# A change to a kernel

A Trainium2 kernel in Tile for eight cores. Each change is traced through the code before it is run; then its result is given, and at the end why.

## The inputs

From the reference program:

~~~python
D_MODEL = 2048
BATCH = 1
SEQ = 256
DEPTH = 1
CHUNK = 64
N_BRANCH = 4
BRANCH_WIDTH = D_MODEL // 2
POOL_WIDTH = BRANCH_WIDTH
POOL_WINDOWS = (2, 4, 8, 16)
POOL_GROUP = POOL_WIDTH // len(POOL_WINDOWS)
SSD_INNER = BRANCH_WIDTH
SSD_HEADDIM = 64
SSD_HEADS = SSD_INNER // SSD_HEADDIM
SSD_STATE = 128
SSD_GROUPS = 4
SSD_HPG = SSD_HEADS // SSD_GROUPS
SSD_CONV = 4
SSD_CONV_DIM = SSD_INNER + 2 * SSD_GROUPS * SSD_STATE
SSD_NORM_GROUPS = SSD_GROUPS
HGRN_KDIM = 128
HGRN_HEADS = BRANCH_WIDTH // HGRN_KDIM
HGRN_VDIM = BRANCH_WIDTH // HGRN_HEADS
HGRN_KEY_WIDTH = HGRN_HEADS * HGRN_KDIM
HGRN_VAL_WIDTH = HGRN_HEADS * HGRN_VDIM
MEM_TOKENS = 256
MEM_HEADS = 4
MEM_WIDTH = BRANCH_WIDTH
MEM_HEAD_DIM = MEM_WIDTH // MEM_HEADS
IN_SPLITS = (POOL_WIDTH, SSD_INNER, SSD_CONV_DIM, SSD_HEADS,
             HGRN_KEY_WIDTH, HGRN_KEY_WIDTH, HGRN_VAL_WIDTH, HGRN_VAL_WIDTH,
             MEM_WIDTH, N_BRANCH * D_MODEL)
IN_COLS = sum(IN_SPLITS)
N_EXPERTS = 64
~~~

The reference program's inputs, by name, type and shape, before any split over the cores:

~~~text
x: bfloat16 [1, 256, 2048]
mem: bfloat16 [1, 256, 2048]
w_in: bfloat16 [1, 2048, 17424]
conv_w: bfloat16 [1, 4, 2048]
conv_b: bfloat16 [1, 2048]
dt_bias: bfloat16 [1, 16]
a_log: bfloat16 [1, 16]
d_skip: bfloat16 [1, 16]
ssd_norm: bfloat16 [1, 1024]
pool_w: bfloat16 [1, 4, 256, 256]
pool_scale: bfloat16 [1, 1024]
hgrn_lb: bfloat16 [1, 1024]
hgrn_norm: bfloat16 [1, 128]
w_mem_kv: bfloat16 [1, 2048, 2048]
w_branch: bfloat16 [1, 4, 1024, 2048]
w_o: bfloat16 [1, 2048, 2048]
ln1_g: bfloat16 [1, 2048]
ln1_b: bfloat16 [1, 2048]
w_router: bfloat16 [1, 2048, 64]
router_bias: bfloat16 [1, 64]
w_exp_gate: bfloat16 [1, 64, 2048, 256]
w_exp_up: bfloat16 [1, 64, 2048, 256]
w_exp_down: bfloat16 [1, 64, 256, 2048]
w_sh_gate: bfloat16 [1, 2048, 256]
w_sh_up: bfloat16 [1, 2048, 256]
w_sh_down: bfloat16 [1, 256, 2048]
ln2_g: bfloat16 [1, 2048]
ln2_b: bfloat16 [1, 2048]
~~~

## The kernel

This version passes the check below. Parts that the changes do not touch are left out, as marked.

~~~python
import numpy as np
import concourse.bass as bass
from concourse import mybir
F32 = mybir.dt.float32
F16 = mybir.dt.float16
BF = mybir.dt.bfloat16
U8 = mybir.dt.uint8
ACT = mybir.ActivationFunctionType
ALU = mybir.AluOpType
AX = mybir.AxisListType
GROUPS = [list(range(8))]
CORES = ("core_a", "core_b", "hbm")
ALPHA = 2.0 ** 0.25
EPS = 1e-5
LEVELS = (128, 64, 32, 16, 8, 4)
CAP = 64
INFLIGHT = 2
def input_shard_spec():
    return {
        "w_branch": (None, None, None, CORES),
        "w_o": (None, CORES, None),
        "w_exp_gate": (None, CORES, None, None),
        "w_exp_up": (None, CORES, None, None),
        "w_exp_down": (None, CORES, None, None),
        "w_sh_gate": (None, None, CORES),
        "w_sh_up": (None, None, CORES),
        "w_sh_down": (None, CORES, None),
    }
def _bf16(a):
    import ml_dtypes
    return a.astype(ml_dtypes.bfloat16)
def _consts(nc):
    c = {}
    eye = np.eye(128, dtype=np.float32)
    c["idb"] = nc.inline_tensor(_bf16(eye), name="c_idb")
    c["idh"] = nc.inline_tensor(eye.astype(np.float16), name="c_idh")
    s = np.arange(128)[:, None]
    t = np.arange(128)[None, :]
    masks = []
    for m in LEVELS[1:]:
        same = (s // (2 * m)) == (t // (2 * m))
        masks.append(same & ((s // m) % 2 == 0) & ((t // m) % 2 == 1))
    masks.append(((s // 4) == (t // 4)) & (s <= t))
    mk = np.stack(masks, 1).astype(np.uint8)
# ... lines 45 to 52 left out
    st[:, 1, :] = 1.0
    c["strict"] = nc.inline_tensor(_bf16(st), name="c_strict")
    A = np.zeros((4, 128, 2, 256), np.float32)
    for gi, w in enumerate((2, 4, 8, 16)):
        M = np.zeros((256, 256), np.float32)
        for l in range(256):
            lo = max(l + 1 - w, 0)
            M[lo:l + 1, l] = 1.0 / (l + 1 - lo)
            M[l, l] -= 1.0
        A[gi] = M.reshape(2, 128, 256).transpose(1, 0, 2)
    c["poolA"] = nc.inline_tensor(A.astype(np.float16), name="c_poolA")
    io = np.broadcast_to(np.arange(CAP, dtype=np.float32)[None, :], (128, CAP)).copy()
    c["iota"] = nc.inline_tensor(io, name="c_iota")
    return c
def kernel(tc, ins, outs):
    nc = tc.nc
    C = _consts(nc)
    pid = nc.partition_id()
    V, S, G, T = nc.vector, nc.scalar, nc.gpsimd, nc.tensor
    out = outs[0][0]
    with tc.manual_schedule(engines={mybir.EngineType.PE}), tc.sbuf_pool(name="cst", bufs=1) as cp, tc.sbuf_pool(name="wts", bufs=12) as wp, \
            tc.sbuf_pool(name="act", bufs=1) as ap, \
            tc.psum_pool(name="pb", bufs=6) as pb, tc.psum_pool(name="pbig", bufs=2) as pbig:
        def bank(dt=F32, cols=512):
            return pb.tile([128, cols], dt, name="bank")
        def wslot():
            return wp.tile([128, 4160], BF, name="w")
        S.preload_act_table_set("natural_log_exp_and_others")
        big = []
        def after(a, b, sync=True):
            tc.add_manual_dep(a.ins, b.ins.name,
                              mybir.DependencyInfo(mybir.DependencyClass.Sync if sync else mybir.DependencyClass.NoSync,
                                                   mybir.DependencyReason.DATA), reason="order")
        def bigload(out_, in_):
            ins_ = nc.sync.dma_start(out=out_, in_=in_)
            if len(big) >= INFLIGHT:
                after(ins_, big[-INFLIGHT])
            big.append(ins_)
            return ins_
        def load3(src, a, tag=None):
            w = wslot() if tag is None else ap.tile([128, 4096], BF, name="wx", tag=tag)
            v = w[:, 0:4096].rearrange("p (a c) -> p a c", a=a)
            bigload(v, src)
            return v
        zb = cp.tile([128, 128], BF, name="zb")
        V.memset(zb[:], 0.0)
        ZR = zb[:].unsqueeze(1).broadcast_to([128, 4, 128])
        def warm(n):
            jk = pbig.tile([128, 512], F32, name="py")
            for i in range(n):
                T.matmul(jk[:], zb[:], ZR, start=True, stop=True)
        idb = cp.tile([128, 128], BF, name="idb")
        nc.scalar.dma_start(out=idb[:], in_=C["idb"][:])
        x_sb = wslot()[:, 0:4096].rearrange("p (t d) -> p t d", t=2)
        xr = ins["x"][0].rearrange("(t p) d -> p t d", p=128)
        for h in range(2):
            bigload(x_sb[:, :, h * 1024:(h + 1) * 1024], xr[:, :, h * 1024:(h + 1) * 1024])
        w_in = ins["w_in"][0]
        wir = w_in.rearrange("(k p) c -> p k c", p=128)
        col0 = pid * 1024 + (pid // 4) * 16
        wA = []
        for i in range(4):
            w = wslot()
            wv = w[:].rearrange("p (k c) -> p k c", k=4)
            if i == 0:
                for hk in range(2):
                    bigload(wv[:, 2 * hk:2 * hk + 2], wir[:, 2 * hk:2 * hk + 2, bass.ds(col0, 1040)])
            else:
                bigload(wv, wir[:, i * 4:(i + 1) * 4, bass.ds(col0, 1040)])
            wA.append(wv)
        m_sb = wslot()[:, 0:4096].rearrange("p (t d) -> p t d", t=2)
        bigload(m_sb, ins["mem"][0].rearrange("(t p) d -> p t d", p=128))
        head = pid // 2
        wkr = ins["w_mem_kv"][0].rearrange("(k p) c -> p k c", p=128)
        w_k = load3(wkr[:, :, bass.ds(head * 256, 256)], 16)
        n_wv = len(big)
        w_v = load3(wkr[:, :, bass.ds(head * 256 + 1024, 256)], 16)
        w_q = load3(wir[:, :, bass.ds(head * 256 + 8208, 256)], 16)
        n_g0 = len(big)
        w_g = [load3(wir[:, :, bass.ds(pid * 256 + 9232 + n * 2048, 256)], 16) for n in range(4)]
        wr = cp.tile([128, 16, 64], BF, name="wr")
        bigload(wr[:], ins["w_router"][0].rearrange("(k p) c -> p k c", p=128))
        pws = wslot()
        pwt = pws[:, 0:2048].rearrange("p (g j c) -> p g j c", g=4, j=2)
        bigload(pwt.rearrange("p g j c -> p (g j) c"), ins["pool_w"][0].rearrange("g (j p) c -> p (g j) c", p=128))
        wshg = pws[:, 2048:3072].rearrange("p (w k c) -> p w k c", w=2, k=16)
        bigload(wshg[:, 0], ins["w_sh_gate"][0].rearrange("(p k) c -> p k c", p=128))
        bigload(wshg[:, 1], ins["w_sh_up"][0].rearrange("(p k) c -> p k c", p=128))
        wsh = cp.tile([128, 2, 16, 32], BF, name="wsh")
        wbr = ins["w_branch"][0].rearrange("n (k p) c -> p (n k) c", p=128)
        n_wb = len(big)
        w_b = [None, load3(wbr[:, 16:32, :], 16)]
        w_b[0] = load3(wbr[:, 0:16, :], 16)
        w_o = load3(ins["w_o"][0].rearrange("(k p) c -> p k c", p=128), 2)
        def cload(name, shape, dt, src):
            t = cp.tile(shape, dt, name=name)
            G.dma_start(out=t[:], in_=src)
            return t
        prm = cp.tile([96, 128], BF, name="prm")
# ... lines 152 to 158 left out
        cwr = ins["conv_w"][0]
        G.dma_start(out=prm[80:84, :], in_=cwr[:, bass.ds(pid * 128, 128)])
        G.dma_start(out=prm[84:88, :], in_=cwr[:, bass.ds(pid * 128 + 1024, 128)])
        G.dma_start(out=prm[88:89, :], in_=ins["conv_b"][:, bass.ds(pid * 128, 128)])
        G.dma_start(out=prm[89:90, :], in_=ins["conv_b"][:, bass.ds(pid * 128 + 1024, 128)])
        G.dma_start(out=prm[90:91, :], in_=ins["hgrn_norm"][:, :])
        idh = cload("idh", [128, 128], F16, C["idh"][:])
        f32c = cload("f32c", [128, 3, 128], F32, C["f32c"][:])
        U32, ONE32, NEG = f32c[:, 0, :], f32c[:, 1, :], f32c[:, 2, :]
        masks = cload("masks", [128, 6, 128], U8, C["masks"][:])
        strict = cload("strict", [128, 2, 128], BF, C["strict"][:])
        poolA = cload("poolA", [128, 2, 256], F16, C["poolA"][bass.ds(head, 1)].rearrange("o p t c -> p (o t) c"))
        iota = cload("iota", [128, CAP], F32, C["iota"][:])
        hp = cp.tile([128, 3, 2], BF, name="hp")
        G.dma_start(out=hp[:, 0, :], in_=ins["dt_bias"][0, bass.ds(pid * 2, 2)].partition_broadcast(128))
        G.dma_start(out=hp[:, 1, :], in_=ins["a_log"][0, bass.ds(pid * 2, 2)].partition_broadcast(128))
        dsk = cp.tile([128, 1], BF, name="dsk")
        for h in range(2):
            G.dma_start(out=dsk[h * 64:(h + 1) * 64, :],
                        in_=ins["d_skip"][0, bass.ds(pid * 2 + h, 1)].partition_broadcast(64))
        rb = cp.tile([32, 64], BF, name="rb")
        G.dma_start(out=rb[:], in_=ins["router_bias"][0, :].partition_broadcast(32))
        eps = cp.tile([128, 1], F32, name="eps")
        V.memset(eps[:], EPS)
        one = cp.tile([128, 1], F32, name="one")
        V.memset(one[:], 1.0)
        xT = ap.tile([128, 16, 256], BF, name="xT", tag="B0")
        mT = ap.tile([128, 16, 256], BF, name="mT", tag="B1")
        def sigm(dst, src):
            S.activation(dst, src, ACT.Exp, scale=-1.0)
            S.activation(dst, dst, ACT.Ln, bias=one[0:dst.shape[0], 0:1])
            S.activation(dst, dst, ACT.Exp, scale=-1.0)
        def transpose_in(src, dst, nb=4):
            for q in range(4):
                ps = bank(BF, 1024)
                pv = ps[:].rearrange("p (k t) -> p k t", k=4)
                for k in range(4):
                    for t in range(2):
                        T.transpose(pv[:, k, t * 128:(t + 1) * 128], src[:, t, (q * 4 + k) * 128:(q * 4 + k + 1) * 128], idb[:])
                if q % 2 == 0:
                    V.tensor_copy(dst[:, q * 4:q * 4 + 4, :], pv)
                else:
                    S.copy(dst[:, q * 4:q * 4 + 4, :], pv)
        accs = [bank() for _ in range(4)]
        dtpt = pbig.tile([128, 512], F32, name="py")
        dtp = dtpt[:]
        for b in [x_[:] for x_ in accs] + [dtp]:
            T.matmul(b, zb[:], ZR, start=True, stop=False, skip_group_check=True)
        transpose_in(x_sb, xT, 1)
        a_src = ap.tile([128, 8, 264], F16, name="a_src", tag="AS")
        a_rx = ap.tile([128, 8, 264], F16, name="a_rx", tag="AR")
        for i in range(4):
            if i == 3:
                prp = pbig.tile([128, 1024], BF, name="py")
                T.transpose(prp[:, 0:96], prm[:], idb[0:96, 0:96])
                par = cp.tile([128, 96], F32, name="par")
                V.tensor_copy(par[:], prp[:, 0:96])
                PSC, L1G, L1B, L2G, L2B, SSN = par[:, 0:8], par[:, 8:24], par[:, 24:40], par[:, 40:56], par[:, 56:72], par[:, 72:80]
                CWX, CWB, CBX, CBB, HGN = par[:, 80:84], par[:, 84:88], par[:, 88:89], par[:, 89:90], par[:, 90:91]
                ncb = cp.tile([128, 2], F32, name="ncb")
                V.tensor_scalar(ncb[:], par[:, 88:90], -1.0, None, ALU.mult)
                dg = ap.tile([128, 2, 4, 128], BF, name="dg", tag="h1")
                for j in (4, 5, 6, 7, 0, 1, 2, 3):
                    V.tensor_scalar(dg[:, j // 4, j % 4, :], idb[:], par[:, 80 + j:81 + j], None, ALU.mult)
            for k in range(4):
                kt = i * 4 + k
                last = kt == 15
                for ct in range(8):
                    T.matmul(accs[ct // 2][:, (ct % 2) * 256:(ct % 2) * 256 + 256], wA[i][:, k, ct * 128:(ct + 1) * 128],
                             xT[:, kt, :], start=False, stop=last, skip_group_check=True)
                for t in range(2):
                    T.matmul(dtp[:, t * 16:(t + 1) * 16], xT[:, kt, t * 128:(t + 1) * 128], wA[i][:, k, 1024:1040],
                             start=False, stop=last, skip_group_check=True)
        for b in range(4):
            o = a_src[:, 2 * b:2 * b + 2, 0:256]
            i_ = accs[b][:].rearrange("p (s c) -> p s c", s=2)
            if b % 2 == 0:
                V.tensor_copy(o, i_)
            else:
                S.copy(o, i_)
        a_done = V.tensor_copy(a_src[:, :, 256:264].bitcast(F32).rearrange("p s (t h) -> p s t h", t=2),
                      dtp[:, 0:32].rearrange("p (t s h) -> p s t h", t=2, h=2))
        with tc.collective(replica_groups=GROUPS, shared_outs=[a_rx[:]], sems=1) as cc:
            n = cc.remote_dma_broadcast_einops(a_rx[:].bitcast(F32), a_src[:].bitcast(F32), remote_sem=cc.sems[0], rearrange="R p S f -> S p R f")
            cc.wait_inc(cc.sems[0], n, acquire=[a_rx[:]])
        after(big[n_wv], a_done)
        U_, Z_, XS_, BC_, Q_, F_, I_, GG_ = [a_rx[:, r, 0:256] for r in range(8)]
        dtr = a_rx[:, 3, 256:264].bitcast(F32).rearrange("p (t h) -> p t h", t=2)
        y03 = ap.tile([128, 2, 256], F16, name="y03")
        y12 = ap.tile([128, 2, 256], F16, name="y12")
        transpose_in(m_sb, mT)
        hpf = ap.tile([128, 2, 2], F32, name="hpf")
        V.tensor_copy(hpf[:], hp[:, 0:2, :])
        S.activation(hpf[:, 1, :], hpf[:, 1, :], ACT.Exp)
        dskf = ap.tile([128, 1], F32, name="dskf")
        V.tensor_copy(dskf[:], dsk[:])
        xh = ap.tile([128, 16, 128], BF, name="xh", tag="HW")
        V.tensor_copy(xh[:], xT[:, :, bass.ds((V.partition_id() % 2) * 128, 128)])
        kT = ap.tile([128, 2, 256], F16, name="kT", tag="KT")
        vm = ap.tile([128, 2, 256], F16, name="vm", tag="VM")
        qT = ap.tile([128, 2, 128], F16, name="qT", tag="qT")
        ps = bank()
        for c in range(2):
            for k in range(16):
                T.matmul(ps[:, c * 256:(c + 1) * 256], w_k[:, k, c * 128:(c + 1) * 128], mT[:, k, :], start=k == 0, stop=k == 15)
        S.copy(kT[:].rearrange("p c m -> p (c m)"), ps[:])
        cvb = []
        for j, src in ((1, BC_), (0, XS_)):
            ps = bank()
            for sh in range(4):
                T.matmul(ps[:, sh:256], dg[:, j, 3 - sh, :], src[:, 0:256 - sh], start=sh == 0, stop=sh == 3, skip_group_check=True)
            cvb.append(ps)
        cs = ap.tile([128, 2, 256], F32, name="cs", tag="EM")
        bch = ap.tile([128, 256], F16, name="bch", tag="bch")
        xsh = ap.tile([128, 256], F16, name="xsh")
        def conv_silu(j, dst):
            S.activation(cs[:, j, :], cvb[j][:, 0:256], ACT.Exp, scale=-1.0, bias=ncb[:, 1 - j:2 - j])
            S.activation(cs[:, j, :], cs[:, j, :], ACT.Ln, bias=one[:, 0:1])
            S.activation(cs[:, j, :], cs[:, j, :], ACT.Exp, scale=-1.0)
            return V.scalar_tensor_tensor(dst, cvb[j][:, 0:256], par[:, 89 - j:90 - j], cs[:, j, :], ALU.add, ALU.mult)
        bc_done = conv_silu(0, bch[:])
        after(big[n_g0 + 1], bc_done)
        bca = ap.tile([128, 8, 256], F16, name="bca", tag="BCA")
# ... lines 282 to 284 left out
        lf = ap.tile([128, 256], F32, name="lf", tag="LF")
        S.activation(lf[:], F_, ACT.Exp, scale=-1.0)
        S.activation(lf[:], lf[:], ACT.Ln, bias=one[:, 0:1])
        kf = ap.tile([128, 256], F32, name="kf", tag="kf")
        S.activation(kf[:], lf[:], ACT.Exp, scale=-1.0)
        bb = ap.tile([128, 256], F32, name="bb")
        V.tensor_tensor_scan(bb[:], one[:, 0:1].broadcast_to([128, 256]), lf[:], 0.0, ALU.mult, ALU.add)
        dt_ = ap.tile([128, 2, 2], F32, name="dt_")
        t1 = ap.tile([128, 2, 2], F32, name="t1")
        t2 = ap.tile([128, 2, 2], F32, name="t2")
# ... lines 295 to 300 left out
        ad = ap.tile([128, 2, 2], F32, name="ad")
        V.scalar_tensor_tensor(ad[:], dt_[:], -1.0, hpf[:, 1:2, :].broadcast_to([128, 2, 2]), ALU.mult, ALU.mult)
        adb = ap.tile([128, 2, 2, 128], F32, name="adb", tag="ADB")
        G.tensor_copy(adb[:].rearrange("p t h c -> p (t h) c"),
                      ad[:].rearrange("p t h -> p (t h)").unsqueeze(2).broadcast_to([128, 4, 128]))
        sg = ap.tile([128, 3, 256], F32, name="sg", tag="SG")
# ... lines 307 to 310 left out
        qf = ap.tile([128, 256], F32, name="qf", tag="qf")
        G.tensor_tensor(qf[:], Q_, sg[:, 1, :], ALU.mult)
        ee = ap.tile([128, 6, 256], F32, name="ee", tag="B4")
# ... lines 314 to 323 left out
        b4 = ap.tile([128, 256], F32, name="b4", tag="b4t")
        b4v = bb[:].rearrange("p (n m) -> p n m", m=4)
        V.tensor_tensor(b4[:].rearrange("p (n m) -> p n m", m=4), b4v, b4v[:, :, 0:1].broadcast_to([128, 64, 4]), ALU.subtract)
        e4 = ap.tile([128, 2, 256], F32, name="e4", tag="E4")
# ... lines 328 to 330 left out
        zs = ap.tile([128, 256], F32, name="zs", tag="zs")
        G.tensor_tensor(zs[:], Z_, sg[:, 0, :], ALU.mult)
        gs = ap.tile([128, 256], F32, name="gs", tag="gs")
        G.tensor_tensor(gs[:], GG_, sg[:, 2, :], ALU.mult)
        ps = bank(F16, 1024)
# ... lines 336 to 338 left out
        uv = ap.tile([128, 4, 128], F16, name="uv")
        V.tensor_copy(uv[:].rearrange("p c m -> p (c m)"), ps[:, 0:512])
        ps = bank()
# ... lines 342 to 345 left out
        ps = bank()
# ... lines 347 to 353 left out
        nacs = ap.tile([128, 2, 2], F32, name="nacs")
# ... lines 355 to 364 left out
        em = ap.tile([128, 2, 3, 128], F32, name="em", tag="EM")
# ... lines 366 to 371 left out
        xd = ap.tile([128, 2, 128], F16, name="xd")
# ... lines 373 to 376 left out
        ps = bank()
# ... lines 378 to 381 left out
        qk = ap.tile([128, 6, 256], F16, name="qk", tag="QK")
        for j, m in enumerate(LEVELS):
            def hv(a, s):
                return a.rearrange("p (n s m) -> p n s m", s=2, m=m)[:, :, s, :]
# ... lines 386 to 389 left out
        att = ap.tile([128, 3, 128], F16, name="att")
        G.memset(att[:], 0.0)
        gl = ap.tile([128, 8, 256], F16, name="gl", tag="B5")
        def gate_mm(n, d, ps):
            for k in range(16):
                T.matmul(ps[:, d * 256:(d + 1) * 256], w_g[n][:, k, d * 128:(d + 1) * 128], xT[:, k, :], start=k == 0, stop=k == 15)
        def gate_act(n, ps):
            gtmp = ap.tile([128, 512], F32, name="gtmp", tag="HW")
            S.activation(gtmp[:], ps[:], ACT.Exp, scale=-1.0)
            S.activation(gtmp[:], gtmp[:], ACT.Ln, bias=one[:, 0:1])
            S.activation(gl[:, 2 * n:2 * n + 2, :].rearrange("p d t -> p (d t)"), gtmp[:], ACT.Exp, scale=-1.0)
        gp0 = bank()
        gate_mm(0, 0, gp0)
        ps = bank()
        for c in range(2):
            T.matmul(ps[:, 0:256], qT[:, c, :], kT[:, c, :], start=c == 0, stop=c == 1)
        mx = ap.tile([128, 4], F32, name="mx")
        V.tensor_reduce(mx[:, 0:1], ps[:, 0:256], AX.X, ALU.max)
        V.tensor_scalar(mx[:, 1:2], mx[:, 0:1], -1.0 / 16.0, None, ALU.mult)
        pr = ap.tile([128, 256], F32, name="pr", tag="PRR")
        S.activation(pr[:], ps[:, 0:256], ACT.Exp, bias=mx[:, 1:2], scale=1.0 / 16.0, accum_out=mx[:, 2:3])
        V.reciprocal(mx[:, 3:4], mx[:, 2:3])
        prh = ap.tile([128, 256], F16, name="prh", tag="qT")
# ... lines 413 to 415 left out
        bT = ap.tile([128, 256], F16, name="bT")
        cT = ap.tile([128, 256], F16, name="cT")
# ... lines 418 to 423 left out
        mm = ap.tile([128, 2, 384], F16, name="mm", tag="PWX")
        for h in range(2):
            V.tensor_tensor(mm[:, h, :], em[:, h, :, :].rearrange("p b c -> p (b c)"), psg[:, 0:384], ALU.mult)
        def att_level(j):
            ph = bank()
            for t in range(2):
                cols = slice(t * 128, (t + 1) * 128)
                if j < 6:
                    T.matmul(ph[:, cols], qk[:, j, cols], qk[:, j, cols], start=True, stop=True)
                else:
                    T.matmul(ph[:, cols], e4[:, 1, cols], e4[:, 0, cols], start=True, stop=True)
            V.copy_predicated(att[:, 0:3:2, :], masks[:, j - 1:j, :].broadcast_to([128, 2, 128]),
                              ph[:, 0:256].rearrange("p (t c) -> p t c", t=2))
        ps = bank(F16, 1024)
        for c in range(2):
            T.transpose(ps[:, c * 128:(c + 1) * 128], prh[:, c * 128:(c + 1) * 128], idh[:])
        pT = ap.tile([128, 2, 128], F16, name="pT")
# ... lines 441 to 445 left out
        ps = bank()
# ... lines 447 to 450 left out
        ya = ap.tile([128, 8, 2, 256], F16, name="ya", tag="B2")
        yb = ap.tile([128, 8, 2, 256], F16, name="yb", tag="B3")
        def gather(dst, src):
            with tc.collective(replica_groups=GROUPS, shared_outs=[dst[:]], sems=1) as cc:
                n = cc.remote_dma_broadcast_einops(dst[:].rearrange("p r n t -> p r (n t)"), src[:].rearrange("p n t -> p (n t)"),
                                                   remote_sem=cc.sems[0], repeat="R p f -> S p R f")
                cc.wait_inc(cc.sems[0], n, acquire=[dst[:]])
# ... lines 458 to 460 left out
        for h, py in ((0, psy), (1, psy2)):
# ... lines 462 to 469 left out
        ysd = ap.tile([128, 256], F32, name="ysd", tag="xo")
        for h, py in ((0, psy), (1, psy2)):
# ... lines 472 to 478 left out
        osq = ap.tile([128, 256], F32, name="osq", tag="LF")
        S.activation(osq[:], po[:, 0:256], ACT.Square)
        V.tensor_tensor(y12[:, 0, :], ysd[:], zs[:], ALU.mult)
        og = ap.tile([128, 256], F32, name="og", tag="PRR")
# ... lines 483 to 487 left out
        rs = ap.tile([128, 256], F32, name="rs", tag="b4t")
# ... lines 489 to 499 left out
        xo = ap.tile([128, 16, 2, 16], BF, name="xo", tag="xo")
# ... lines 501 to 503 left out
        yp = ap.tile([128, 8, 256], F16, name="yp", tag="BCA")
# ... lines 505 to 512 left out
        mg = ap.tile([128, 2, 256], F32, name="mg", tag="ADB")
        mgh = ap.tile([128, 2, 256], F16, name="mgh", tag="KT")
        def yk(n, k):
            if n == 0:
                return yp[:, k, :]
            if n == 1:
                return yf[:, k, :]
            if n == 2:
                return yb[:, k, 1, :]
            h, c = k // 2, k % 2
            return ya[:, 2 * h:2 * h + 2, 1, c * 128:(c + 1) * 128]
        def branch(n, step):
# ... lines 525 to 532 left out
            else:
                tmp = ap.tile([128, 2, 256], F32, name="tmp", tag="E4")
                for d in range(2):
                    V.tensor_tensor(tmp[:, d], pv[:, d], gl[:, 2 * n + d, :], ALU.mult)
                    V.tensor_tensor((mgh if step == 3 else mg)[:, d], mg[:, d], tmp[:, d], ALU.add)
        branch(3, 0)
        yf = ap.tile([128, 8, 256], F16, name="yf", tag="SG")
        fac = ap.tile([128, 4, 256], F32, name="fac", tag="AS")
        sq32 = ap.tile([128, 8, 256], BF, name="sq32", tag="AR")
# ... lines 542 to 544 left out
        for g in range(0, 4, 2):
            ps = bank()
            for gg in range(2):
                for j in range(2):
                    T.matmul(ps[:, gg * 256:(gg + 1) * 256], strict[:, 1, :], sq32[:, 2 * (g + gg) + j, :], start=j == 0, stop=j == 1)
            fv = fac[:, g:g + 2, :].rearrange("p g t -> p (g t)")
            S.activation(fv, ps[:], ACT.Ln, scale=1.0 / 256.0, bias=eps[:, 0:1])
            S.activation(fv, fv, ACT.Exp, scale=-0.5)
            for r in range(2 * g, 2 * g + 4):
                if r % 4 == 3:
                    S.activation(yf[:, r, :], yb[:, r, 0, :], ACT.Copy, scale=SSN[:, r:r + 1])
                    G.tensor_tensor(yf[:, r, :], yf[:, r, :], fac[:, r // 2, :], ALU.mult)
                else:
                    V.scalar_tensor_tensor(yf[:, r, :], yb[:, r, 0, :], SSN[:, r:r + 1], fac[:, r // 2, :], ALU.mult, ALU.mult)
        branch(0, 2)
        branch(1, 3)
        part = ap.tile([128, 2, 8, 8, 32], F16, name="part", tag="B1")
        prx = ap.tile([128, 2, 8, 256], F16, name="prx", tag="B2")
        def evac_part(ps, d2, engine_v, part):
            for dd in range(2):
                o = part[:, d2 // 4, :, (d2 % 4) * 2 + dd, :].rearrange("p s (j q) -> p j s q", j=2)
                i_ = ps[:, dd * 256:(dd + 1) * 256].rearrange("p (j s q) -> p j s q", j=2, s=8)
                if engine_v:
                    h = V.tensor_copy(o, i_)
                else:
                    h = S.copy(o, i_)
            return h
        for d2 in range(8):
            ps = bank()
            for dd in range(2):
                dt0 = (d2 * 2 + dd) * 128
                for k in range(2):
                    T.matmul(ps[:, dd * 256:(dd + 1) * 256], w_o[:, k, dt0:dt0 + 128], mgh[:, k, :], start=k == 0, stop=k == 1)
            wo_done = evac_part(ps, d2, d2 % 2 == 0, part)
        warm(14)
        with tc.collective(replica_groups=GROUPS, shared_outs=[prx[:]], sems=2) as cc:
            ns = [cc.remote_dma_broadcast_einops(prx[:, q], part[:, q].rearrange("p s d t -> p s (d t)"), remote_sem=cc.sems[q],
                                                 rearrange="R p S f -> S p R f") for q in range(2)]
            for q in range(2):
                cc.wait_inc(cc.sems[q], ns[q], acquire=[prx[:, q]])
        def layer_norm(pre, dst, gg, bb_, half_done=None):
            pvt = pre[:].rearrange("p (d t) -> p t d", d=16)
            sq = ap.tile([128, 512], F32, name="lnsq", tag="E4")
            st = ap.tile([128, 64], F32, name="lnst")
            S.activation(sq[:], pre[:], ACT.Square)
            V.tensor_reduce(st[:, 0:32], pvt, AX.X, ALU.add)
            V.tensor_reduce(st[:, 32:64], sq[:].rearrange("p (d t) -> p t d", d=16), AX.X, ALU.add)
            warm(5)
            pl = bank()
            T.matmul(pl[:, 0:64], ONE32, st[:], start=True, stop=True)
            mu = ap.tile([128, 64], F32, name="lnmu")
            V.tensor_scalar(mu[:], pl[:, 0:64], 1.0 / 2048.0, None, ALU.mult)
            m2 = ap.tile([128, 32], F32, name="lnm2")
            V.tensor_tensor(m2[:], mu[:, 0:32], mu[:, 0:32], ALU.mult)
            V.tensor_tensor(mu[:, 32:64], mu[:, 32:64], m2[:], ALU.subtract)
            V.tensor_scalar(mu[:, 32:64], mu[:, 32:64], 0.0, None, ALU.max)
            S.activation(mu[:, 32:64], mu[:, 32:64], ACT.Ln, bias=eps[:, 0:1])
            S.activation(mu[:, 32:64], mu[:, 32:64], ACT.Exp, scale=-0.5)
            p3 = pre[:].rearrange("p (d t) -> p d t", d=16)
            mub = mu[:, 0:32].unsqueeze(1)
            rsb = mu[:, 32:64].unsqueeze(1)
            for hf in range(2):
                for eng, a, b in ((V, 0, 6), (G, 6, 8)):
                    r = slice(hf * 8 + a, hf * 8 + b)
                    sh = [128, b - a, 32]
                    pp = p3[:, r, :]
                    eng.tensor_tensor(pp, pp, mub.broadcast_to(sh), ALU.subtract)
                    eng.tensor_tensor(pp, pp, rsb.broadcast_to(sh), ALU.mult)
                    eng.tensor_tensor(pp, pp, gg[:, r].unsqueeze(2).broadcast_to(sh), ALU.mult)
                    eng.tensor_tensor(dst[:, r, :], pp, bb_[:, r].unsqueeze(2).broadcast_to(sh), ALU.add)
                if half_done is not None:
                    half_done(hf)
        def sum_parts(rxs):
            ps = bank()
            for q in range(2):
                n = 0
                for rx in rxs:
                    for r in range(8):
                        T.matmul(ps[:, q * 256:(q + 1) * 256], idh[:], rx[:, q, r, :], start=n == 0, stop=n == 8 * len(rxs) - 1)
                        n += 1
            return ps
        ps = sum_parts([prx])
        pre = ap.tile([128, 512], F32, name="pre", tag="ADB")
        V.scalar_tensor_tensor(pre[:], xo[:].rearrange("p d j q -> p (d j q)"), ALPHA, ps[:], ALU.mult, ALU.add)
        h1 = ap.tile([128, 16, 32], F32, name="h1", tag="h1")
        hh = ap.tile([128, 16, 32], BF, name="hh", tag="kf")
        hl = ap.tile([128, 16, 32], BF, name="hl", tag="qf")
        hw = ap.tile([32, 2048], BF, name="hw", tag="HW")
        ww = ap.tile([32, 64], F32, name="ww")
# ... lines 634 to 636 left out
        def ln1_half(q):
            r = slice(q * 8, q * 8 + 8)
            S.copy(hh[:, r, :], h1[:, r, :])
            ps = bank(BF, 1024)
            for k in range(8):
                T.transpose(ps[0:32, k * 128:(k + 1) * 128], hh[:, q * 8 + k, :], idb[:])
            for k in range(8):
                T.matmul(rps[0:32, 0:64], hh[:, q * 8 + k, :], wr[:, q * 8 + k, :], start=(q == 0 and k == 0), stop=False)
            S.copy(hw[:, q * 1024:q * 1024 + 512], ps[0:32, 0:512])
            hw_done.append(V.tensor_copy(hw[:, q * 1024 + 512:q * 1024 + 1024], ps[0:32, 512:1024]))
            V.tensor_tensor(hl[:, r, :], h1[:, r, :], hh[:, r, :], ALU.subtract)
            for k in range(8):
                T.matmul(rps[0:32, 0:64], hl[:, q * 8 + k, :], wr[:, q * 8 + k, :], start=False, stop=(q == 1 and k == 7))
        layer_norm(pre, h1[:], L1G, L1B, ln1_half)
        H = ap.tile([128, 2, 2048], BF, name="H", tag="B0")
        with tc.collective(replica_groups=GROUPS, shared_outs=[H[:]], sems=1) as cc:
            n = cc.remote_dma_broadcast_einops(H[:], hw[:], remote_sem=cc.sems[0], repeat="R (j p) c -> S (R p) j c",
                                               sizes={"j": 2})
            cc.wait_inc(cc.sems[0], n, acquire=[H[:]])
        sc = ap.tile([32, 64], F32, name="sc")
        sigm(sc[:], rps[0:32, 0:64])
        ch = ap.tile([32, 64], F32, name="ch")
        V.tensor_tensor(ch[:], sc[:], rb[:], ALU.add)
        g8 = ap.tile([32, 8, 8], F32, name="g8")
        for g in range(8):
            V.max(g8[:, g, :], ch[:, g * 8:(g + 1) * 8])
        gsc = ap.tile([32, 8], F32, name="gsc")
        V.tensor_tensor(gsc[:], g8[:, :, 0], g8[:, :, 1], ALU.add)
        gtop = ap.tile([32, 8], F32, name="gtop")
        V.max(gtop[:], gsc[:])
        gm = ap.tile([32, 8], U8, name="gm")
        cm = ap.tile([32, 8, 8], F32, name="cm")
        V.memset(cm[:], -1e4)
        V.tensor_scalar(gm[:], gsc[:], gtop[:, 3:4], None, ALU.is_ge)
        V.copy_predicated(cm[:], gm[:].unsqueeze(2).broadcast_to([32, 8, 8]), ch[:].rearrange("p (g e) -> p g e", g=8))
        etop = ap.tile([32, 8], F32, name="etop")
        V.max(etop[:], cm[:].rearrange("p g e -> p (g e)"))
        wt = ap.tile([32, 64], F32, name="wt")
        wsum = ap.tile([32, 2], F32, name="wsum")
        V.scalar_tensor_tensor(wt[:], cm[:].rearrange("p g e -> p (g e)"), etop[:, 7:8], sc[:], ALU.is_ge, ALU.mult)
        V.tensor_reduce(wsum[:, 0:1], wt[:], AX.X, ALU.add)
        V.reciprocal(wsum[:, 1:2], wsum[:, 0:1])
        ww_done = V.tensor_scalar(ww[:], wt[:], wsum[:, 1:2], 2.5, ALU.mult, ALU.mult)
        W = ap.tile([128, 2, 64], F32, name="W")
        with tc.collective(replica_groups=GROUPS, shared_outs=[W[:]], sems=1) as cc:
            n = cc.remote_dma_broadcast_einops(W[:], ww[:], remote_sem=cc.sems[0], repeat="R (j p) c -> S (R p) j c",
                                               sizes={"j": 2})
            cc.wait_inc(cc.sems[0], n, acquire=[W[:]])
        def glu(ps, nw, dst):
            sgt = ap.tile([128, 2 * nw], F32, name="glus%d" % nw, tag="E4")
            sigm(sgt[:], ps[:, 0:2 * nw])
            V.tensor_tensor(sgt[:], sgt[:], ps[:, 0:2 * nw], ALU.mult)
            V.tensor_tensor(dst, sgt[:], ps[:, 2 * nw:4 * nw], ALU.mult)
        hT = ap.tile([128, 16, 256], BF, name="hT", tag="B2")
        for q in range(4):
            ps = bank(BF, 1024)
            pv = ps[:].rearrange("p (k t) -> p k t", k=4)
            for k in range(4):
                for j in range(2):
                    T.transpose(pv[:, k, j * 128:(j + 1) * 128], H[:, j, q * 4 + k:2048:16], idb[:])
            if q % 2 == 0:
                S.copy(hT[:, q * 4:q * 4 + 4, :], pv)
            else:
                V.tensor_copy(hT[:, q * 4:q * 4 + 4, :], pv)
        warm(6)
        wm = ap.tile([128, 2, 8], F32, name="wm")
        V.tensor_copy(wm[:], W[:, :, bass.ds(vp * 8, 8)])
        sel = ap.tile([128, 2, 8], BF, name="sel")
        V.tensor_scalar(sel[:], wm[:], 0.0, None, ALU.is_gt)
        ps = bank()
        T.matmul(ps[:, 0:8], strict[:, 0, :], sel[:, 0, :], start=True, stop=True)
        T.matmul(ps[:, 8:16], strict[:, 1, :], sel[:, 0, :], start=True, stop=False)
        T.matmul(ps[:, 8:16], strict[:, 0, :], sel[:, 1, :], start=False, stop=True)
        pos = ap.tile([128, 16], F32, name="pos")
        V.tensor_scalar(pos[:], sel[:].rearrange("p j e -> p (j e)"), 1.0, -1e4, ALU.subtract, ALU.mult)
        V.tensor_tensor(pos[:], pos[:], ps[:, 0:16], ALU.add)
        Gt = ap.tile([128, 2, 8, CAP], BF, name="Gt", tag="EM")
        Gw = ap.tile([128, 2, 8, CAP], BF, name="Gw", tag="QK")
        posv = pos[:].rearrange("p (j e) -> p j e", j=2)
        for q in range(4):
            V.tensor_tensor(Gt[:, :, 2 * q:2 * q + 2, :], iota[:].unsqueeze(1).unsqueeze(1).broadcast_to([128, 2, 2, CAP]),
                            posv[:, :, 2 * q:2 * q + 2].unsqueeze(3).broadcast_to([128, 2, 2, CAP]), ALU.is_equal)
        G.tensor_tensor(Gw[:], Gt[:], wm[:].unsqueeze(3).broadcast_to([128, 2, 8, CAP]), ALU.mult)
        ysb2 = [ap.tile([128, 2, 2048], BF, name="ysb%d" % i, tag="B%d" % (3 + i)) for i in range(2)]
        weg, weu, wed = ins["w_exp_gate"][0], ins["w_exp_up"][0], ins["w_exp_down"][0]
        xgs, wes, acts = {}, {}, {}
        n_e = len(big)
        for q in range(4):
            for i in range(2):
                e = 2 * q + i
                wes[e] = (load3(weg[e].rearrange("(k p) c -> p k c", p=128), 16, "B1" if e == 4 else None),
                          load3(weu[e].rearrange("(k p) c -> p k c", p=128), 16, "B4" if e == 4 else None),
                          load3(wed[e].rearrange("(k p) c -> p k c", p=128), 2))
        after(big[n_wb + 1], y12_done)
        after(big[n_e + 6], wo_done)
        after(big[n_e + 9], ww_done)
        def gather_tok(q):
            xg = ap.tile([128, 16, 128], BF, name="xg%d" % (q % 2), tag=("AS", "AR")[q % 2])
            for half in range(4):
                ps = bank()
                for k in range(4):
                    kt = half * 4 + k
                    for j in range(2):
                        T.matmul(ps[:, k * 128:(k + 1) * 128], H[:, j, kt * 128:(kt + 1) * 128],
                                 Gt[:, j, 2 * q:2 * q + 2, :], start=j == 0, stop=j == 1)
                o = xg[:, half * 4:half * 4 + 4, :].rearrange("p k c -> p (k c)")
                if half % 2 == 0:
                    V.tensor_copy(o, ps[:])
                else:
                    S.copy(o, ps[:])
            xgs[q] = xg
        def gate_up(e):
            ps = bank()
            for wi in range(2):
                for f in range(2):
                    o = ps[:, (wi * 2 + f) * CAP:(wi * 2 + f + 1) * CAP]
                    for k in range(16):
                        T.matmul(o, wes[e][wi][:, k, f * 128:(f + 1) * 128], xgs[e // 2][:, k, (e % 2) * CAP:(e % 2 + 1) * CAP],
                                 start=k == 0, stop=k == 15)
            a = ap.tile([128, 2, CAP], BF, name="aex%d" % (e % 3))
            glu(ps, CAP, a[:].rearrange("p f t -> p (f t)"))
            acts[e] = a
        def down(q):
            for c in range(4):
                py = pbig.tile([128, 512], F32, name="py")
                for f in range(2):
                    for i in range(2):
                        T.matmul(py[i * CAP:(i + 1) * CAP, :], acts[2 * q + i][:, f, :],
                                 wes[2 * q + i][2][:, f, c * 512:(c + 1) * 512], start=f == 0, stop=f == 1)
                o = ysb2[q // 2][:, q % 2, c * 512:(c + 1) * 512]
                if c % 2 == 0:
                    V.tensor_copy(o, py[:])
                else:
                    S.copy(o, py[:])
        gather_tok(0)
        gate_up(0)
# ... lines 773 to 778 left out
        wsd = ap.tile([128, 512], BF, name="wsd", tag="gs")
        for j in range(4):
            G.dma_start(out=wsd[32 * j:32 * j + 32, :], in_=ins["w_sh_down"][0][:, j * 512:(j + 1) * 512])
        psh, psu = bank(), bank()
        for w, ps in enumerate((psh, psu)):
            for k in range(16):
                T.matmul(ps[0:32, 0:256], wsh[:, w, k, :], hT[:, k, :], start=k == 0, stop=k == 15)
        sgs = ap.tile([32, 256], F32, name="sgs", tag="zs")
        sigm(sgs[:], psh[0:32, 0:256])
        V.tensor_tensor(sgs[:], sgs[:], psh[0:32, 0:256], ALU.mult)
        ash = ap.tile([128, 4, 256], BF, name="ash", tag="ADB")
        G.memset(ash[:], 0.0)
        for j in range(4):
            r = slice(32 * j, 32 * j + 32)
            V.tensor_tensor(ash[r, j, :], sgs[:], psu[0:32, 0:256], ALU.mult)
        gate_up(4)
        down(1)
        gather_tok(3)
        gate_up(5)
        down(2)
        GwT = ap.tile([128, 4, 256], BF, name="GwT", tag="PWX")
        ps = bank(BF, 1024)
        for q in range(4):
            for j in range(2):
                T.transpose(ps[:, q * 256 + j * 128:q * 256 + (j + 1) * 128],
                            Gw[:, j, 2 * q:2 * q + 2, :].rearrange("p e c -> p (e c)"), idb[:])
        S.copy(GwT[:].rearrange("p q t -> p (q t)"), ps[:])
        def combine(qs, dst, with_shared):
            for d2 in range(8):
                ps = bank()
                for dd in range(2):
                    dt0 = (d2 * 2 + dd) * 128
                    o = ps[:, dd * 256:(dd + 1) * 256]
                    for n_, q in enumerate(qs):
                        T.matmul(o, ysb2[q // 2][:, q % 2, dt0:dt0 + 128], GwT[:, q, :], start=n_ == 0,
                                 stop=n_ == len(qs) - 1 and not with_shared)
                    if with_shared:
                        T.matmul(o, wsd[:, dt0 % 512:dt0 % 512 + 128], ash[:, dt0 // 512, :], start=False, stop=True)
                evac_part(ps, d2, d2 % 2 == 0, dst)
        early = ap.tile([128, 2, 8, 8, 32], F16, name="early", tag="B0")
        prxe = ap.tile([128, 2, 8, 256], F16, name="prxe", tag="B1")
        prx2 = ap.tile([128, 2, 8, 256], F16, name="prx2", tag="B2")
        combine((0, 1, 2), early, True)
        with tc.collective(replica_groups=GROUPS, shared_outs=[prxe[:]], sems=2) as cc:
            ns = [cc.remote_dma_broadcast_einops(prxe[:, q], early[:, q].rearrange("p s d t -> p s (d t)"), remote_sem=cc.sems[q],
                                                 rearrange="R p S f -> S p R f") for q in range(2)]
            for q in range(2):
                cc.wait_inc(cc.sems[q], ns[q], acquire=[prxe[:, q]])
        gate_up(6)
        gate_up(7)
        down(3)
        part2 = ap.tile([128, 2, 8, 8, 32], F16, name="part2", tag="B0")
        combine((3,), part2, False)
        warm(14)
        with tc.collective(replica_groups=GROUPS, shared_outs=[prx2[:]], sems=2) as cc:
            ns = [cc.remote_dma_broadcast_einops(prx2[:, q], part2[:, q].rearrange("p s d t -> p s (d t)"), remote_sem=cc.sems[q],
                                                 rearrange="R p S f -> S p R f") for q in range(2)]
            for q in range(2):
                cc.wait_inc(cc.sems[q], ns[q], acquire=[prx2[:, q]])
        ps = sum_parts([prxe, prx2])
        pre2 = ap.tile([128, 512], F32, name="pre2", tag="EM")
        V.scalar_tensor_tensor(pre2[:], h1[:].rearrange("p d t -> p (d t)"), ALPHA, ps[:], ALU.mult, ALU.add)
        ob = ap.tile([128, 16, 32], BF, name="ob", tag="VM")
        fo = ap.tile([32, 2, 1024], BF, name="fo", tag="HW")
        fin = ap.tile([128, 2, 2, 1024], BF, name="fin", tag="B3")
        ov = out.rearrange("(j q) (h c) -> q h j c", j=2, h=2)
        warm(8)
        def ln2_half(q):
            ps = bank(BF, 1024)
            for k in range(8):
                T.transpose(ps[0:32, k * 128:(k + 1) * 128], ob[:, q * 8 + k, :], idb[:])
            S.copy(fo[:, q, 0:512], ps[0:32, 0:512])
            V.tensor_copy(fo[:, q, 512:1024], ps[0:32, 512:1024])
        layer_norm(pre2, ob[:], L2G, L2B, ln2_half)
        with tc.collective(replica_groups=GROUPS, shared_outs=[fin[:]], sems=2) as cc:
            ns = [cc.remote_dma_broadcast_einops(fin[:, q], fo[:, q], remote_sem=cc.sems[q], repeat="R (j p) c -> S (R p) j c",
                                                 sizes={"j": 2}) for q in range(2)]
            for q in range(2):
                cc.wait_inc(cc.sems[q], ns[q], acquire=[fin[:, q]])
        for q in range(2):
            nc.sync.dma_start(out=ov[:, q], in_=fin[:, q])
~~~

## The check

Each version is built for the chip and then run in the instruction-level simulator with its race detector on. The run must end, and the outputs must be finite and agree with the reference within bounds. A version can fail by a data race, a semaphore race, a deadlock, NaN or inf, wrong values, a read of memory that it has not written, or a refusal by the build. The simulator fills memory that was never written with NaN and refuses most reads of bytes that still belong to an earlier tile. Tile gives a tile its slot at its first write; tiles of one tag take their slots in the order in which the code first writes them, while other ready work may be reordered; a deadlock over slots is found when the kernel is built. The race detector takes semaphore waits and drains, with what follows from them, as order. Queue order serves between TensorE's matmuls and transposes, except in the row-tile case below; on another engine it does not order a compute instruction's write after an earlier compute instruction's read, whatever the distance. It also counts as data races, when nothing orders them, two engines on one PSUM bank and 32-partition quadrant, reads included; two matmuls from different row tiles of one tiling mode into one bank and quadrant; and two Pool instructions in which different Q7 cores both read or both write the same 16 partitions, the cores being counted from each operand's start partition. A wait on an engine's compute instruction covers its earlier compute instructions. Most reads of SBUF or PSUM bytes last written under another tensor's name are refused, padding included.

## Change 1, to the kernel above

~~~diff
--- before.py
+++ after.py
@@ -4,6 +4,7 @@
 F32 = mybir.dt.float32
 F16 = mybir.dt.float16
 BF = mybir.dt.bfloat16
+I32 = mybir.dt.int32
 U8 = mybir.dt.uint8
 ACT = mybir.ActivationFunctionType
 ALU = mybir.AluOpType
@@ -14,6 +15,7 @@
 EPS = 1e-5
 LEVELS = (128, 64, 32, 16, 8, 4)
 CAP = 64
+BASE = 64
 INFLIGHT = 2
 def input_shard_spec():
     return {
@@ -89,10 +91,13 @@
                 after(ins_, big[-INFLIGHT])
             big.append(ins_)
             return ins_
-        def load3(src, a, tag=None):
+        def load3(src, a, tag=None, chain=True):
             w = wslot() if tag is None else ap.tile([128, 4096], BF, name="wx", tag=tag)
             v = w[:, 0:4096].rearrange("p (a c) -> p a c", a=a)
-            bigload(v, src)
+            if chain:
+                bigload(v, src)
+            else:
+                nc.sync.dma_start(out=v, in_=src)
             return v
         zb = cp.tile([128, 128], BF, name="zb")
         V.memset(zb[:], 0.0)
@@ -717,6 +722,13 @@
             V.tensor_tensor(Gt[:, :, 2 * q:2 * q + 2, :], iota[:].unsqueeze(1).unsqueeze(1).broadcast_to([128, 2, 2, CAP]),
                             posv[:, :, 2 * q:2 * q + 2].unsqueeze(3).broadcast_to([128, 2, 2, CAP]), ALU.is_equal)
         G.tensor_tensor(Gw[:], Gt[:], wm[:].unsqueeze(3).broadcast_to([128, 2, 8, CAP]), ALU.mult)
+        pcn = bank()
+        for j in range(2):
+            T.matmul(pcn[:, 0:8], strict[:, 1, :], sel[:, j, :], start=j == 0, stop=j == 1)
+        cnt = ap.tile([128, 2], F32, name="cnt")
+        cnti = ap.tile([128, 1], I32, name="cnti")
+        V.tensor_reduce(cnt[:, 0:1], pcn[:, 0:8], AX.X, ALU.max)
+        V.tensor_copy(cnti[:], cnt[:, 0:1])
         ysb2 = [ap.tile([128, 2, 2048], BF, name="ysb%d" % i, tag="B%d" % (3 + i)) for i in range(2)]
         weg, weu, wed = ins["w_exp_gate"][0], ins["w_exp_up"][0], ins["w_exp_down"][0]
         xgs, wes, acts = {}, {}, {}
@@ -815,10 +827,58 @@
                     if with_shared:
                         T.matmul(o, wsd[:, dt0 % 512:dt0 % 512 + 128], ash[:, dt0 // 512, :], start=False, stop=True)
                 evac_part(ps, d2, d2 % 2 == 0, dst)
-        early = ap.tile([128, 2, 8, 8, 32], F16, name="early", tag="B0")
-        prxe = ap.tile([128, 2, 8, 256], F16, name="prxe", tag="B1")
+        early = ap.tile([128, 2, 8, 8, 32], F16, name="early", tag="B1")
+        prxe = ap.tile([128, 2, 8, 256], F16, name="prxe", tag="B0")
         prx2 = ap.tile([128, 2, 8, 256], F16, name="prx2", tag="B2")
         combine((0, 1, 2), early, True)
+        rv = nc.values_load(cnti[0:1, 0:1], min_val=0, max_val=256,
+                            skip_runtime_bounds_check_because="a count of at most 256 tokens")
+        with tc.If(rv > BASE):
+            with tc.For_i(0, 8, 1) as e:
+                wgo = load3(weg[bass.ds(e, 1)].rearrange("o (k p) c -> p (o k) c", p=128), 16, chain=False)
+                wuo = load3(weu[bass.ds(e, 1)].rearrange("o (k p) c -> p (o k) c", p=128), 16, chain=False)
+                wdo = load3(wed[bass.ds(e, 1)].rearrange("o (k p) c -> p (o k) c", p=128), 2, chain=False)
+                for c in range((256 - BASE + CAP - 1) // CAP):
+                    po_ = ap.tile([128, 2, 2], F32, name="po_")
+                    V.tensor_scalar(po_[:, :, 0:1], posv[:, :, bass.ds(e, 1)], float(BASE + c * CAP), None, ALU.subtract)
+                    V.tensor_copy(po_[:, :, 1:2], wm[:, :, bass.ds(e, 1)])
+                    gto = ap.tile([128, 2, CAP], BF, name="gto", tag="bT")
+                    gwo = ap.tile([128, 2, CAP], BF, name="gwo", tag="cT")
+                    V.tensor_tensor(gto[:], iota[:].unsqueeze(1).broadcast_to([128, 2, CAP]),
+                                    po_[:, :, 0:1].broadcast_to([128, 2, CAP]), ALU.is_equal)
+                    V.tensor_tensor(gwo[:], gto[:], po_[:, :, 1:2].broadcast_to([128, 2, CAP]), ALU.mult)
+                    xgo = ap.tile([128, 16, CAP], BF, name="xgo", tag="AS")
+                    for h in range(2):
+                        ps = bank()
+                        for k in range(8):
+                            for j in range(2):
+                                T.matmul(ps[:, k * CAP:(k + 1) * CAP], H[:, j, (h * 8 + k) * 128:(h * 8 + k + 1) * 128], gto[:, j, :],
+                                         start=j == 0, stop=j == 1)
+                        V.tensor_copy(xgo[:, h * 8:h * 8 + 8, :].rearrange("p k c -> p (k c)"), ps[:])
+                    ps = bank()
+                    for wi, w in enumerate((wgo, wuo)):
+                        for f in range(2):
+                            for k in range(16):
+                                T.matmul(ps[:, (wi * 2 + f) * CAP:(wi * 2 + f + 1) * CAP], w[:, k, f * 128:(f + 1) * 128], xgo[:, k, :],
+                                         start=k == 0, stop=k == 15)
+                    aco = ap.tile([128, 2, CAP], BF, name="aco", tag="pT")
+                    glu(ps, CAP, aco[:].rearrange("p f t -> p (f t)"))
+                    yo = ap.tile([CAP, 2048], BF, name="yo", tag="SG")
+                    for q in range(4):
+                        ps = bank()
+                        for f in range(2):
+                            T.matmul(ps[0:CAP, :], aco[:, f, :], wdo[:, f, q * 512:(q + 1) * 512], start=f == 0, stop=f == 1)
+                        S.copy(yo[:, q * 512:(q + 1) * 512], ps[0:CAP, :])
+                    ps = bank(BF, 1024)
+                    for j in range(2):
+                        T.transpose(ps[0:CAP, j * 128:(j + 1) * 128], gwo[:, j, :], idb[:])
+                    gwt = ap.tile([CAP, 256], BF, name="gwt", tag="xd")
+                    V.tensor_copy(gwt[:], ps[0:CAP, 0:256])
+                    for dt0 in range(16):
+                        ps = bank()
+                        T.matmul(ps[:, 0:256], yo[:, dt0 * 128:(dt0 + 1) * 128], gwt[:], start=True, stop=True)
+                        o = early[:, dt0 // 8, :, dt0 % 8, :].rearrange("p s (j q) -> p j s q", j=2)
+                        V.tensor_tensor(o, o, ps[:, 0:256].rearrange("p (j s q) -> p j s q", j=2, s=8), ALU.add)
         with tc.collective(replica_groups=GROUPS, shared_outs=[prxe[:]], sems=2) as cc:
             ns = [cc.remote_dma_broadcast_einops(prxe[:, q], early[:, q].rearrange("p s d t -> p s (d t)"), remote_sem=cc.sems[q],
                                                  rearrange="R p S f -> S p R f") for q in range(2)]
@@ -827,7 +887,7 @@
         gate_up(6)
         gate_up(7)
         down(3)
-        part2 = ap.tile([128, 2, 8, 8, 32], F16, name="part2", tag="B0")
+        part2 = ap.tile([128, 2, 8, 8, 32], F16, name="part2", tag="B1")
         combine((3,), part2, False)
         warm(14)
         with tc.collective(replica_groups=GROUPS, shared_outs=[prx2[:]], sems=2) as cc:
~~~

### Trace

1. Hunks in order.
 - `I32` and `BASE = 64` are added.
 - `load3` gains `chain=True`; with False it issues a plain sync DMA and does not append to `big`.
 - After `Gw`: a bank `pcn`, two matmuls, and tiles `cnt` and `cnti`.
 - `early` moves from tag B0 to B1, and `prxe` from B1 to B0.
 - After `combine((0, 1, 2), early, True)`: `rv`, a `tc.If`, a `For_i` over 8 experts, and three chunks that read `H`, `posv`, `wm` and add into `early`. SBUF tags used are bT, cT, AS, pT, SG, xd, E4, new `po_`, and weight slots `w`.
 - `part2` moves from B0 to B1.

2. `load3` and the `big` indices. `n_wv`, `n_g0`, `n_wb` and `n_e` count entries of `big`. Could the new loads shift them? All earlier calls keep `chain=True`, and the new ones use `nc.sync.dma_start(out=v, in_=src)`. The expert loads still append 24 entries, and the three `after` calls come before the loop. The indices are unchanged.

3. The count. `strict[:, 1, :]` is all ones by `st[:, 1, :] = 1.0`. Trip j=0 has start True, stop False; j=1 the reverse. Each row of `pcn[:, 0:8]` therefore holds the selected count per local expert over 256 tokens. `tensor_reduce` has one PSUM input and writes `cnt[:, 0:1]`; column 1 of `cnt` is never read. `tensor_copy` converts to int32 in SBUF, and counts up to 256 are exact. `values_load(cnti[0:1, 0:1])` reads a word written under that name. VectorE reads `pcn` through tracked dependencies, and the next user of that bank waits for its release.

4. Tag B0. Its sequence is now xT, H, prxe. Does prxe arrive while `H` is still read? The last reads of `H` are `H[:, j, (h * 8 + k) * 128:...]` inside the If, and the collective comes after it in code. Peers on other cores may skip their loops and reach the send first. `shared_outs=[prxe[:]]` makes the tile part of the collective's handshake, in which peers wait for a ready signal, and this core's slot is released only after the readers of `H`. Skipping on one side and looping on the other costs waiting only, since neither block holds a collective.

5. Tag B1. The sequence is mT, part, the `wx` of expert 4's gate, early, part2. `wx` is last read by `gate_up(4)`, which is issued before `combine`. `part` was sent long before. `part2` first writes in `combine((3,), ...)`, after the prxe collective in code, so it waits for the reads of `early` by that send. `prxe` itself lives in B0 until `sum_parts([prxe, prx2])`, and nothing later takes B0. No cycle appears: part2 needs early's send, the send needs peers' B0, and peers' B0 needs only their own If.

6. Weight slots. Up to `w_o` there are 1+4+1+1+1+1+4+1+2+1 = 17 tiles; the experts add 24-2 = 22, giving 39. At the If, experts 6 and 7 still hold 6 of the 12 slots, while experts 0 to 5 have been consumed by `down(0)` (its call lies in left-out lines), `down(1)` and `down(2)`. The loop takes three slots, and first writes of `w` before it (ending at expert 7's down) need only earlier tiles. 6+3 = 9 fits in 12, so the build has slots to give.

7. Borrowed tags in the loop.
 - AS: `xgo` needs 16*64*2 = 2048 bytes; its predecessor `xg0` for q=2 is last read by `gate_up(5)`, while `xg1` (q=3, needed after the If) sits in AR.
 - SG: `yo` is 4096 bytes, the size of `yf`, which was last used in `branch(1, 3)`.
 - bT and cT: 2*64*2 = 256 bytes against 512. pT: 256 against 512. xd: 512 against 512.
 - E4 is taken by `glu` as before.
 - `acts[6]` and `acts[7]` are written after the If.
 Growth is `cnt`, `cnti` and `po_`, a few padded words.

8. Chunk arithmetic. `range((256 - 64 + 63) // 64)` is 3 trips, c=0, 1, 2, with bases 64, 128, 192. `pos` is (sel-1)*-1e4 plus rank, so an unselected token is near 1e4 and matches no iota. At c=0 ranks 64 to 127 map to slots 0 to 63; at c=2 ranks 192 to 255. The main path compares iota 0 to 63, so no rank counts twice. Both columns of `po_` are written before being read. Expert e=0, 4, 7 index `posv` and `wm` with extent 8, in range.

9. Loop matmuls. The gather at h=0, k=0 writes columns 0:64, at k=7 448:512; each j pair closes before the next start clears bits, so finished sums remain. The gate and up groups write columns 0, 64, 128 and 192, each of width 64, and `glu(ps, 64)` reads 0:256. The down product writes `ps[0:64, :]`, 512 fp32 columns, one bank. Transposes write `ps[0:64, 0:256]`, exactly what `gwt` reads. The final product has K=64 and M=128, starting at partition 0. Every stationary operand starts at partition 0, so there is one row position and no second row tile in a bank.

10. Adding into `early`. `combine` puts dt at `[d2 // 4, :, (d2 % 4) * 2 + dd]`. For dt0=0 the loop gives [0, 0]; for 9, combine has d2=4, dd=1, giving [1, 1], and the loop 9//8=1, 9%8=1; for 15 both give [1, 7]. The rearrangement matches `evac_part`. The add takes one PSUM input and one SBUF input, output fp16 in SBUF, which VectorE may do. ScalarE wrote half of `early`; the VectorE update follows through tracked dependencies, and both sends follow it.

11. Is `early` missing data if the If is skipped? `combine` fills all 16 dt values first, so the block only adds. A skipped block leaves the passing arithmetic, since each rank below 64 is already handled. If it runs, it adds terms that the capped path dropped, in the direction of an uncapped sum.

12. Operands and DMA. `bass.ds(e, 1)` on DRAM with "(o k)" where o is 1 gives the shape of `v`: 16 by 256, or 2 by 2048 for down. VectorE reads dynamic columns of fp32 tiles. No GpSimd or DMA operand touches PSUM. Loop trips reuse bufs=1 tiles, whose orders Tile tracks, and the default back edge is a full barrier.

13. Left-out lines: the rest of the `strict` constant and some calls between `gate_up(0)` and `wsd`; nothing rests on a guess there. The riskiest new access is a peer's write of `prxe` into B0 while this core reads `H`; `shared_outs=[prxe[:]]`, with the slot's release after the loop, closes it. How the builder treats a runtime If under manual TensorE order stays as residual risk. No fault is met on the lines traced, so the forecast is a pass.

Verdict before the run: it passes the check (chance of passing: 77 in 100).

### Result

The version passed the check.

## Why change 1 passed

A near version deadlocked:

~~~text
concourse.bass_interp.DeadlockException: Deadlock detected!
Tile early_2224 (needed by I-2236, InstTensorCopy from kernel.py::573) is waiting for a slot of tag 'B0' of pool 'act' (bufs=1); all of that tag's slots are held by H_1330.
Tile bank_2293 (needed by I-2294, InstMatmult from kernel.py::825) is waiting for a slot of tag 'bank' (without tag= or offset=, a tile's tag is its name) of pool 'pb' (bufs=6); all of that tag's slots are held by bank_2227, bank_2238, bank_2249, bank_2260, bank_2271, bank_2282.
If the tiles on a line above must be live at the same time, raise bufs= for their tag or give some of them another tag.
[cut]
~~~

From that version to this one:

~~~diff
--- before.py
+++ after.py
@@ -828,6 +828,6 @@
                         T.matmul(o, wsd[:, dt0 % 512:dt0 % 512 + 128], ash[:, dt0 // 512, :], start=False, stop=True)
                 evac_part(ps, d2, d2 % 2 == 0, dst)
-        early = ap.tile([128, 2, 8, 8, 32], F16, name="early", tag="B0")
-        prxe = ap.tile([128, 2, 8, 256], F16, name="prxe", tag="B1")
+        early = ap.tile([128, 2, 8, 8, 32], F16, name="early", tag="B1")
+        prxe = ap.tile([128, 2, 8, 256], F16, name="prxe", tag="B0")
         prx2 = ap.tile([128, 2, 8, 256], F16, name="prx2", tag="B2")
         combine((0, 1, 2), early, True)
@@ -888,5 +888,5 @@
         gate_up(7)
         down(3)
-        part2 = ap.tile([128, 2, 8, 8, 32], F16, name="part2", tag="B0")
+        part2 = ap.tile([128, 2, 8, 8, 32], F16, name="part2", tag="B1")
         combine((3,), part2, False)
         warm(14)
~~~

Easiest to break was where `early` gets its slot. `combine((0, 1, 2), early, True)` writes `early` before the `If`, yet `T.matmul(..., H[:, j, ...], gto[:, j, :])` inside it still reads `H`. The `act` pool has `bufs=1`, so one tag cannot hold both.

The near version gave `early` tag "B0". Its message says so: `early_2224` waits for "B0", held by `H_1330`. The copy I-2236 could not run, so no bank of `combine` drained; all six `bank` slots filled and `bank_2293` waited as a seventh. `H` could be released only after readers that stand behind that copy. Tile found this while building, so no program existed.

Here `tag="B1"` puts `early` behind expert 4's gate weights, last read by `gate_up(4)` before `combine`. `prxe` takes "B0" and is needed only by the collective after the loop, when `H` is finished. `part2` had to move as well: `prxe` lives until `sum_parts([prxe, prx2])`, which needs `part2`'s send, so `part2` on "B0" would wait on its own consumer (by the code; not run). On "B1" it waits only for `early`'s send.

The rule comes from the message: a tile waits until its tag has a free slot.

On a chip. No chip run of this version is shown, and a pass in the simulator leaves that open.

The trace in hindsight. The forecast was right. Step 5 decided it: `early` follows a `wx` already consumed by `gate_up(4)`, and `part2` waits only for `early`'s send. Step 4 supplied the other half, that the last reads of `H` lie inside the `If`, ahead of `prxe` on the same tag. The near version's error is what happens when the tile written before those reads shares their tag. Step 4's account of the peers' handshake and step 12's of the loop's reuse rested on how the builder behaves. The pass settles that the build finds slots under a runtime `If` with manual TensorE order, step 13's open doubt. It does not show that any count exceeded 64, so whether the loop body was executed is unknown.

To carry over. When a later block gains new reads of an old tile, check every tile of the same single-slot tag whose first write comes before those reads, and follow the displaced tags through to their own last readers.
